# A change to a kernel

A Trainium2 kernel in raw Bass. Each change is traced through the code before it is run; then its result is given, and at the end why.

## The inputs

From the reference program:

~~~python
D_MODEL = 1024
BATCH = 1
SEQ = 512
DEPTH = 2
PLE_DIM = 256
HEAD_DIM = 64
CHUNK = 128
A_HEADS = 4
A_WIDTH = A_HEADS * HEAD_DIM
B_HEADS = 6
B_WIDTH = B_HEADS * HEAD_DIM
RET_THETA = 10000.0
C_HEADS = 6
C_KV_HEADS = 2
C_GROUP = C_HEADS // C_KV_HEADS
C_WIDTH = C_HEADS * HEAD_DIM
C_KV_WIDTH = C_KV_HEADS * HEAD_DIM
WINDOW = 128
ROPE_THETA = 500000.0
ROPE_DIM = HEAD_DIM // 4
MIX_WIDTH = A_WIDTH + B_WIDTH + C_WIDTH
IN_SIZES = (A_WIDTH, A_WIDTH, B_WIDTH, B_WIDTH, B_WIDTH, B_WIDTH, C_WIDTH, C_KV_WIDTH, C_KV_WIDTH)
IN_WIDTH = 2 * A_WIDTH + 4 * B_WIDTH + C_WIDTH + 2 * C_KV_WIDTH
D_FF = ((8 * D_MODEL + 3 * 256 - 1) // (3 * 256)) * 256
EPS = 1e-6
NEG_INF = -1e30
kernel_name = 'hymba_style_gmlp_retention_swa_hybrid'
_drawn_inputs = setup_inputs
def setup_inputs(seed: int = 0) -> dict:
    key = jax.random.key(seed)
    ks = jax.random.split(key, 19)
    f32 = jnp.float32
    def nrm(k, shape, scale):
        return jax.random.normal(k, shape, f32) * scale
    def gain(k, shape):
        return 1.0 + 0.1 * jax.random.normal(k, shape, f32)
    return {
        'x': nrm(ks[0], (BATCH, SEQ, D_MODEL), 1.0),
        'p': nrm(ks[1], (DEPTH, BATCH, SEQ, PLE_DIM), 1.0),
        'norm_mix_pre': gain(ks[2], (DEPTH, D_MODEL)),
        'w_in': nrm(ks[3], (DEPTH, D_MODEL, IN_WIDTH), D_MODEL ** -0.5),
        'gmlp_ln_w': gain(ks[4], (DEPTH, A_WIDTH)),
        'gmlp_ln_b': nrm(ks[5], (DEPTH, A_WIDTH), 0.02),
        'gmlp_ws': nrm(ks[6], (DEPTH, A_HEADS, CHUNK, CHUNK), CHUNK ** -0.5),
        'gmlp_bs': 1.0 + nrm(ks[7], (DEPTH, A_HEADS, CHUNK), 0.1),
        'ret_gn_w': gain(ks[8], (DEPTH, B_WIDTH)),
        'attn_sinks': nrm(ks[9], (DEPTH, C_HEADS), 0.5),
        'w_out': nrm(ks[10], (DEPTH, MIX_WIDTH, D_MODEL), MIX_WIDTH ** -0.5),
        'norm_mix_post': gain(ks[11], (DEPTH, D_MODEL)),
        'norm_ffn_pre': gain(ks[12], (DEPTH, D_MODEL)),
        'w_ffn_in': nrm(ks[13], (DEPTH, D_MODEL, 2 * D_FF), D_MODEL ** -0.5),
        'w_ffn_out': nrm(ks[14], (DEPTH, D_FF, D_MODEL), D_FF ** -0.5),
        'norm_ffn_post': gain(ks[15], (DEPTH, D_MODEL)),
        'w_ple_gate': nrm(ks[16], (DEPTH, D_MODEL, D_MODEL), D_MODEL ** -0.5),
        'w_ple_proj': nrm(ks[17], (DEPTH, PLE_DIM, D_MODEL), PLE_DIM ** -0.5),
        'ple_norm': gain(ks[18], (DEPTH, D_MODEL)),
    }
def setup_inputs(seed=0):
    import zlib
    import numpy as np
    out = dict(_drawn_inputs(seed))
    spreads = {}
    factors = {'gmlp_ln_b': 6.022, 'attn_sinks': 3.251}
    for name, (base, spread) in spreads.items():
        noise = np.random.default_rng([zlib.crc32(name.encode()), seed]).standard_normal(out[name].shape)
        drawn = base * np.exp(spread * noise) if base else spread * noise
        out[name] = jnp.asarray(drawn.astype(out[name].dtype))
    for name, factor in factors.items():
        out[name] = (out[name] * factor).astype(out[name].dtype)
    return out
~~~

## The kernel

This version passes the check below. Parts that the changes do not touch are left out, as marked.

~~~python
import numpy as np
import concourse.bass as bass
from concourse import mybir
F32 = mybir.dt.float32
F32R = mybir.dt.float32r
BF16 = mybir.dt.bfloat16
I32 = mybir.dt.int32
ALU = mybir.AluOpType
ACT = mybir.ActivationFunctionType
AX = mybir.AxisListType
P = 128
D = 1024
S = 512
TILES = S // P
KD = D // P
HD = 64
A_HEADS = 4
B_HEADS = 6
C_HEADS = 6
BW = B_HEADS * HD
AW = A_HEADS * HD
FF = 2816
FCH = FF // P
PLE = 256
EPS = 1e-6
NEG = -1e30
SLOTS = 3
PLAIN = 3
RAWS = 5
PIECE = 1024
GROUPS = {
# ... lines 32 to 39 left out
GNAMES = list(GROUPS)
def plan_strips():
    strips = []
    for g, (_, width) in GROUPS.items():
        n = 1 if width == 256 else 2
        strips += [("in", g, i) for i in range(n)]
    strips += [("out", None, i) for i in (3, 2, 1, 0)]
    strips += [("ffn", None, j) for j in range(FCH)]
    strips += [("fo", None, i) for i in range(FCH // 2)]
    strips += [("ple", None, 0)]
    return strips
STRIPS = plan_strips()
NS = len(STRIPS)
SIDX = {s: i for i, s in enumerate(STRIPS)}
F0 = SIDX[("ffn", None, 0)]
FO0 = SIDX[("fo", None, 0)]
FAST = range(PLAIN, FCH)
NF = len(FAST)
LAST = FCH - 1
def slot_of(g):
    layer, s = divmod(g, NS)
    return (layer * (NS - NF + 1) + (s if s < FO0 else s - NF + 1)) % SLOTS
def plan_products():
    order = []
    for j in FAST:
        order += [(1, j), (5, j), (6, j)]
        order += [(7, j - 1)] if j > PLAIN else []
        order += [(3, j), (2, j)]
        order += [(4, j - 1)] if j > PLAIN else []
    return order + [(7, LAST), (4, LAST)]
PRODUCTS = plan_products()
OPERANDS = ["A11", "A12", "S1", "S3", "A22", "S2", "S4"]
LEFT = {1: "A11", 2: "A12", 3: "S4", 4: "A22", 5: "S1", 6: "S2", 7: "S3"}
RIGHT = {1: (0, 0), 2: (1, 0), 3: (1, 1)}
GATE = [1, 5, 6, 3, 7, 2, 4]
GLEFT = {1: "A11", 2: "A12", 3: "S4", 4: "A22", 5: "S1", 6: "S2", 7: "S3"}
GRIGHT = {1: "B11", 2: "B21", 3: "B22", 4: "T4", 5: "T1", 6: "T2", 7: "T3"}
USED_BY = {left: p for p, left in LEFT.items()}
COMBOS = ["S1", "S2", "S4", "S3"]
LOWS = ["A11", "S1", "S2", "S4"]
def plan_mixers():
    at = {}
    def put(u, *e):
        at.setdefault(u, []).append(e)
# ... lines 84 to 97 left out
def plan_schedule(depth):
# ... lines 99 to 102 left out
    layer = 0
    def add(*e, lay=None):
        ev.append((layer if lay is None else lay, e))
    def mm(strip, m, lay=None):
        add("mm", strip, m, lay=lay)
    def close(strip):
        add("conv", SIDX[strip] + SLOTS)
# ... lines 110 to 131 left out
    for layer in range(depth):
        at = plan_mixers()
# ... lines 134 to 153 left out
        mm(o[1], 2)
        assert not at, at
        mm(o[0], 3)
        close(o[0])
# ... lines 158 to 197 left out
        add("split", 7)
        for i in range(1, len(fo) - 2):
            for m in (2, 3, 0, 1):
                mm(fo[i], m)
# ... lines 202 to 299 left out
ACT_EVAC = ["ckv", "cq", "bv", "a", "bg"]
DVE_EVAC = ["bk", "bq"]
POSTS = ["mix", "ffn", "ple"]
TSTAGES = ["mix", "ffn", "gate"]
# ... lines 304 to 306 left out
    def angles(half, theta):
        inv = (1.0 / (f(theta) ** (np.arange(half, dtype=f) / f(half)))).astype(f)
        a = (pos[:, None] * inv[None, :]).astype(f).reshape(TILES, P, half).transpose(1, 0, 2)
        return np.cos(a).astype(f).reshape(P, -1), np.sin(a).astype(f).reshape(P, -1)
# ... lines 311 to 321 left out
TABLE_COLS = {}
# ... lines 323 to 327 left out
TABLE_W = _at
def build_trunk(nc, depth, x_in, p_t, pre_mix, w_in, ln_w, ln_b, ws_t, bs_t, gn_w, sinks, w_out,
                post_mix, pre_ffn, w_ffn_in, w_ffn_out, post_ffn, w_gate, w_ple, ple_norm,
                table, later, out):
    KB = 1024
    BASE = (nc.sbuf_base + 31) // 32 * 32
    def place(name, shape, dt, kb):
        return nc.alloc_sbuf_tensor_at(name, shape, dt, offset=BASE + int(kb * KB))
# ... lines 336 to 351 left out
    one = place("one", [P, 256], F32, 199)
    two = place("two", [P, 256], F32, 220)
    raw = [place(f"raw{i}", [P, PIECE], F32, (136, 140, 144, 212, 216)[i]) for i in range(RAWS)]
    w_hi = [place(f"w_hi{i}", [P, 2 * PIECE], F32R, 148 + 8 * i) for i in range(SLOTS)]
    w_lo = [place(f"w_lo{i}", [P, 2 * PIECE], F32R, 172 + 8 * i) for i in range(SLOTS)]
    post_w = place("post_w", [P, D], F32, 196)
    mix_col = place("mix_col", [P, KD], F32, 204.21875)
# ... lines 359 to 407 left out
    t1_hi = place("t1_hi", [P, 4, 512], F32R, 212)
    raw_a, low_a = (place(f"{n}_a", [P, 6, 2, 4, P], t, 124)[:, 0:6:5] for n, t in (("raw", F32), ("low", F32R)))
    raw_b, low_b = (place(f"{n}_b", [P, 2, 2, 4, P], t, 116) for n, t in (("raw", F32), ("low", F32R)))
    kept = {5: place("kept5", [P, 2, 512], F32, 132),
            6: place("kept6", [P, 2, 512], F32, 60)}
# ... lines 413 to 417 left out
    p_raw = place("p_raw", [P, 2, S], F32, 68)
    p_hi = place("p_hi", [P, 2, S], F32R, 72)
    p_lo = place("p_lo", [P, 2, S], F32R, 76)
    def T_(name):
        a, b = TABLE_COLS[name]
        return tab[:, a:b]
    tiny_at = [0]
    def small(n):
        a = tiny_at[0]
        tiny_at[0] += n
        return tiny[:, a:a + n]
# ... lines 429 to 454 left out
    banks = [nc.alloc_psum_tensor(f"bank{i}", [P, 512], F32) for i in range(8)]
    sems = {}
    def sem(name):
        sems[name] = nc.alloc_semaphore(name)
        return sems[name]
# ... lines 460 to 467 left out
    pre_w_loaded = sem("pre_w_loaded")
    mix_col_loaded = sem("mix_col_loaded")
    ple_w_loaded = sem("ple_w_loaded")
    p_loaded = sem("p_loaded")
    stored = sem("stored")
    x_first = sem("x_first")
    first_raw = [sem(f"first_raw{i}") for i in range(2)]
    first_hi = sem("first_hi")
    still_zero = sem("still_zero")
    first_lo = sem("first_lo")
    hi_ready = sem("hi_ready")
    lo_ready = sem("lo_ready")
    mm_done = sem("mm_done")
    x_T = sem("x_T")
    h_hi_ready = sem("h_hi_ready")
    h_lo_ready = sem("h_lo_ready")
    post_sq = sem("post_sq")
    post_r = sem("post_r")
    x_new = sem("x_new")
    ple_ready = sem("ple_ready")
    pre_sq = sem("pre_sq")
    pre_r = sem("pre_r")
    xn_ready = sem("xn_ready")
    evac_act = sem("evac_act")
    evac_dve = sem("evac_dve")
    ck_roped = sem("ck_roped")
    cq_roped = sem("cq_roped")
    b_roped = sem("b_roped")
    v_summed = sem("v_summed")
    v_ready = sem("v_ready")
    state_zero = sem("state_zero")
    swa_T = sem("swa_T")
    swa_cT = sem("swa_cT")
    swa_cur = sem("swa_cur")
    swa_S = sem("swa_S")
    swa_prev = sem("swa_prev")
    swa_m = sem("swa_m")
    swa_exp = sem("swa_exp")
    swa_PT = sem("swa_PT")
    swa_PTm = sem("swa_PTm")
    pt_masked0 = sem("pt_masked0")
    pt_copied1 = sem("pt_copied1")
    pt_copied0 = sem("pt_copied0")
    dv_ready = sem("dv_ready")
    swa_o = sem("swa_o")
    swa_yr = sem("swa_yr")
    ret_T = sem("ret_T")
    ret_kqT = sem("ret_kqT")
    ret_sc = sem("ret_sc")
    ret_scm = sem("ret_scm")
    ret_o = sem("ret_o")
    ret_kv = sem("ret_kv")
    ret_state = sem("ret_state")
    ret_oread = sem("ret_oread")
    ret_v = sem("ret_v")
    ret_r = sem("ret_r")
    ret_yr = sem("ret_yr")
    y_T = sem("y_T")
    y_hi_ready = sem("y_hi_ready")
    y_lo_ready = sem("y_lo_ready")
    ws_ready = sem("ws_ready")
    gm_v = sem("gm_v")
    gm_r = sem("gm_r")
    gm_vn = sem("gm_vn")
    gm_mix = sem("gm_mix")
    gm_ya = sem("gm_ya")
    silu_ready = sem("silu_ready")
    prod_ready = sem("prod_ready")
    h_raw_ready = sem("h_raw_ready")
    t_raw = sem("t_raw")
    t_hi = sem("t_hi")
    t_lo = sem("t_lo")
    st_mm = sem("st_mm")
    st_comb = sem("st_comb")
    st_hi = sem("st_hi")
    st_lo = sem("st_lo")
    st_one = sem("st_one")
    st_two = sem("st_two")
    st_five = sem("st_five")
    st_v = sem("st_v")
    st_c12 = sem("st_c12")
    st_c22 = sem("st_c22")
    st_silu1 = sem("st_silu1")
    st_silu2 = sem("st_silu2")
    st_mid1 = sem("st_mid1")
    st_mid2 = sem("st_mid2")
    mid_hi_ready = sem("mid_hi_ready")
    mid_lo_ready = sem("mid_lo_ready")
    p_hi_ready = sem("p_hi_ready")
    p_lo_ready = sem("p_lo_ready")
    last_x = sem("last_x")
# ... lines 559 to 578 left out
    schedule = plan_schedule(depth)
    order_mm = {(layer, *e[1:]): i for i, (layer, e) in enumerate(
        [entry for entry in schedule if entry[1][0] == "mm"])}
    last_use = {layer * NS + SIDX[strip]: i for (layer, strip, _), i in order_mm.items()}
    order_yT = []
    for layer, e in schedule:
        if e[0] in ("swa_yT", "ret_yT", "gmlp_yT"):
            order_yT += [(layer, e)] * (2 if e[0] == "gmlp_yT" else 1)
    def y_count(layer, e):
        return len(order_yT) - order_yT[::-1].index((layer, e))
    order_T = [(layer, *e[1:]) for layer, e in schedule if e[0] == "T"]
    def t_count(layer, stage, m, half=1):
        return 2 * order_T.index((layer, stage, m)) + half + 1
    order_h = [(*t, half) for t in order_T for half in range(2) if t[1] != "gate" or t[2] < 2 or half]
    def h_count(layer, stage, m, half=1):
        return order_h.index((layer, stage, m, half)) + 1
    order_sum = [(layer, e[1]) for layer, e in schedule if e[0] == "gsum"]
    order_hi, order_lo = ([(layer, e[1]) for layer, e in schedule if e[0] == kind] for kind in ("ghi", "glo"))
    def sum_count(layer, name):
        return order_sum.index((layer, name)) + 1
    def hi_count(layer, name):
        return order_hi.index((layer, name)) + 1
    def lo_count(layer, name):
        return order_lo.index((layer, name)) + 1
    def g_count(layer, p, t=1):
        return 2 * (layer * len(GATE) + GATE.index(p)) + t + 1
    def slot_after(layer, strip):
        return slot_of(layer * NS + SIDX[strip])
    FO9, FO10, PLE0 = ("fo", None, FCH // 2 - 2), ("fo", None, FCH // 2 - 1), ("ple", None, 0)
    def fo_used(layer, i):
        return mm_done, used_count(layer * NS + FO0 + i)
    def right(layer, name):
        def four(t):
            return t[:].rearrange("p (k c) -> p k c", k=4)
        a, b, c = (slot_after(layer, s) for s in (FO9, FO10, PLE0))
        if name == "T2":
            hi, lo = four(w_hi[a]), four(w_lo[b])
            return [(hi[:, 2 * i:2 * i + 2, :], t2_sum[i][:], lo[:, 2 * i:2 * i + 2, :]) for i in range(2)]
        return [{"B11": (b11_hi[:], gw[:, 0:4, 0, :], gw_lo[:, 0:4, 0, :]),
                 "T1": (t1_hi[:], t1_sum[:], t1_lo[:]),
                 "B22": (four(w_lo[a]), gw[:, 4:8, 1, :], gw_lo[:, 4:8, 1, :]),
                 "T3": (four(w_hi[b]), gw[:, 0:4, 1, :], gw_lo[:, 0:4, 1, :]),
                 "B21": (b21_hi[:], gw[:, 4:8, 0, :], gw_lo[:, 4:8, 0, :]),
                 "T4": (four(w_hi[c]), four(w_sum[c]), four(w_lo[c]))}[name]]
    def right_at(layer, name, k):
        parts = right(layer, name)
        hi, _, lo = parts[k // 2] if name == "T2" else parts[0]
        k = k % 2 if name == "T2" else k
        return hi[:, k, :], lo[:, k, :]
    def sums(name):
        place_of, half = {"S1": (raw_b, 1), "S2": (raw_a, 0), "S3": (raw_b, 0), "S4": (raw_a, 1)}[name]
        low = low_b if name in ("S1", "S3") else low_a
        cols = slice(S // 2, S) if name in ("S1", "S2") else slice(0, S // 2)
        hi = (h_hi if name in ("S1", "S4") else h_lo)[:, 0:4, cols].rearrange("p k (t c) -> p t k c", t=2)
        return hi, place_of[:, :, half, :, :], low[:, :, half, :, :]
    def left(name, t):
        first, second = slice(t * P, t * P + P), slice(S // 2 + t * P, S // 2 + t * P + P)
        if name[0] == "S":
            return tuple(both[:, t, :, :] for both in sums(name))
        ks = slice(0, 4) if name == "A11" else slice(4, 8)
        cols = second if name == "A22" else first
        return h_hi[:, ks, cols], None, h_lo[:, ks, cols]
    def g_bank(p, t):
        return banks[{5: 0, 3: 0, 1: 2, 6: 2, 7: 2, 4: 2, 2: 4}[p] + t]
    def t_bank(layer, stage, m, half):
        pair = (0, 2, 1, 3)[m] if stage == "mix" and layer else m
        return banks[2 * pair + half]
    def g_block(p):
        return (2 if p in (7, 4) else 0), slice(512, D) if p in (3, 7) else slice(0, 512)
    order_post = [(layer, *e[1:]) for layer, e in schedule if e[0] == "post"]
    def post_count(layer, stage, m):
        return order_post.index((layer, stage, m)) + 1
    def post_used(n):
        layer, stage, m = order_post[n - 1]
        if stage == "ple":
            return ple_ready, layer * TILES + m + 1
        return x_new, x_count(layer, stage, m)
    def x_count(layer, stage, m):
        return layer * 3 * TILES + TSTAGES.index(stage) * TILES + m + 1
    def pre_count(layer, stage, m):
        return layer * 2 * TILES + (TILES if stage == "ffn" else 0) + m + 1
    def xn_count(layer, m):
        return layer * TILES + m + 1
    def mm_count(layer, strip, m):
        return order_mm[(layer, strip, m)] + 1
    def used_count(g):
        return last_use[g] + 1
    def st_count(layer, p, j):
        return layer * len(PRODUCTS) + PRODUCTS.index((p, j)) + 1
    def nth(layer, j):
        return layer * NF + j - PLAIN + 1
    def freed(layer, name, j):
        if j - 2 in FAST:
            return st_mm, st_count(layer, USED_BY[name], j - 2)
        first = OPERANDS.index(name) < 4
        if j == PLAIN:
            return mm_done, used_count(layer * NS + F0)
        return mm_done, used_count(layer * NS + F0 + (1 if first else 2))
    def operand(layer, name, j, n=512):
        i = OPERANDS.index(name)
        g = layer * NS + F0
        if (j - PLAIN) % 2 == 0:
            slot = slot_of(g)
            three = (w_hi[slot], w_lo[slot], w_sum[slot]) if i < 4 else (ext_hi, ext_lo, ext_sum)
        else:
            slot = slot_of(g + (1 if i < 4 else 2))
            three = w_hi[slot], w_lo[slot], w_sum[slot]
        c = slice(i % 4 * 512, i % 4 * 512 + n)
        return [t[:, c] for t in three]
    def st_bank(p, j):
        return banks[{1: 0, 2: 0, 5: 2, 3: 2, 6: 4, 7: 4, 4: 4}[p] + j % 2]
    def mid_hi(k):
        if k < 4:
            half = (h_hi, h_lo)[k // 2]
            return half[:, k % 2 * 2:k % 2 * 2 + 2, S // 2:S]
        if k < 12:
            return (h_hi[:, k, :] if k < 8 else h_lo[:, k - 4, :]).rearrange("p (h t) -> p h t", h=2)
        return mid_T[:, k - 12, :].rearrange("p (h t) -> p h t", h=2)
    def mid_free(layer, k):
        if k < 4:
            return mm_done, used_count(layer * NS + F0 + PLAIN - 1)
        return st_mm, st_count(layer, 2, LAST) if k < 12 else st_count(layer, 4, LAST)
    def group_final(gname):
        n = 1 if GROUPS[gname][1] == 256 else 2
        return ("in", gname, n - 1)
    def evac(layer, gname, m):
        if gname in ACT_EVAC:
            return evac_act, layer * 4 * len(ACT_EVAC) + 4 * ACT_EVAC.index(gname) + m + 1
        return evac_dve, layer * 4 * len(DVE_EVAC) + 4 * DVE_EVAC.index(gname) + m + 1
    def pieces(g):
        layer, (kind, name, i) = g // NS, STRIPS[g % NS]
        def view(w, k0, kn, c0, cn):
            return w[layer, k0 * P:(k0 + kn) * P, c0:c0 + cn].rearrange("(k p) c -> p k c", p=P)
        if kind == "in":
            c0, width = GROUPS[name]
            kn = KD // (1 if width == 256 else 2)
            return [view(w_in, i * kn + j * kn // 2, kn // 2, c0, width) for j in range(2)]
        if kind == "ffn":
            return [view(w_ffn_in, 0, KD, j * FF + i * P, P) for j in range(2)]
        w = {"out": w_out, "fo": w_ffn_out, "ple": w_ple}[kind]
        return [view(w, 2 * i + j, 1, 0, D) for j in range(2)]
    def piece_size(g):
        kind, name, _ = STRIPS[g % NS]
        return GROUPS[name][1] * (4 if GROUPS[name][1] == 256 else 2) if kind == "in" else PIECE
    QUARTERS = [slice(q * D // 4, (q + 1) * D // 4) for q in range(4)]
    def ends(layer, m):
        return layer == depth - 1 and m == TILES - 1
    def halves_of(layer, p, t):
        if p == 4 and t and layer == depth - 1:
            return slice(0, 256), slice(256, 512)
        return (slice(0, 512),)
    def in_parts(g, j):
        kind, name, i = STRIPS[g % NS]
        n = piece_size(g)
        if kind == "out" and 2 <= 2 * i + j < 5:
            return [(slice(0, n), gn_col[:, 2 * i + j - 2:2 * i + j - 1])]
        if kind != "in":
            return [(slice(0, n), None)]
        width = GROUPS[name][1]
        kn = n // width
        k0 = (i * 2 + j) * kn
        return [(slice(k * width, (k + 1) * width), mix_col[:, k0 + k:k0 + k + 1]) for k in range(kn)]
    def swa_bank(c, g):
        return banks[4 + 2 * (c % 2) + g]
    def ret_y_bank(c):
        return banks[7] if c < TILES - 1 else banks[5]
    with nc.Block() as block:
        @block.sync
        def _(sp):
            def load_x(m):
                sp.dma_start(x[:, m, :], x_in[m * P:(m + 1) * P, :]).then_inc(x_loaded[m], 16)
# ... lines 750 to 752 left out
            for g in range(depth * NS):
# ... lines 754 to 779 left out
                n = piece_size(g)
                for j, view in enumerate(pieces(g)):
                    q = 2 * g + j
                    if q >= RAWS:
# ... lines 784 to 812 left out
            for m in range(TILES - 1):
                sp.wait_ge(x_new, x_count(depth - 1, "gate", m))
                sp.dma_start(out[m * P:(m + 1) * P, 0:512], x[:, m, 0:512]).then_inc(stored, 16)
            for q, cols in enumerate(QUARTERS[0:2]):
                sp.wait_ge(last_x, q + 1)
                sp.dma_start(out[S - P:S, cols], x[:, TILES - 1, cols]).then_inc(stored, 16)
            sp.wait_ge(stored, 16 * (TILES + 3))
        @block.tensor
        def _(pe):
            def mm3(out_ap, a_hi, a_lo, b_hi, b_lo, start, stop):
                pe.matmul(out_ap, a_hi, b_hi, start=start, stop=False, skip_group_check=True)
                pe.matmul(out_ap, a_hi, b_lo, start=False, stop=False, skip_group_check=True)
                return pe.matmul(out_ap, a_lo, b_hi, start=False, stop=stop, skip_group_check=True)
            def ts(m):
                return slice(m * P, (m + 1) * P)
            def mm_in(layer, g, strip, m):
                _, name, i = strip
                width = GROUPS[name][1]
                n = 1 if width == 256 else 2
                kn = KD // n
                if i == 0:
                    gi = GNAMES.index(name)
                    if gi:
                        pe.wait_ge(*evac(layer, GNAMES[gi - 1], m))
                    else:
                        pe.wait_ge(h_lo_ready, h_count(layer, "mix", m, 0))
                hi = w_hi[slot_of(g)][:, 0:kn * width].rearrange("p (k c) -> p k c", k=kn)
                lo = w_lo[slot_of(g)][:, 0:kn * width].rearrange("p (k c) -> p k c", k=kn)
                for k in range(kn):
                    if g == 0 and m == 0 and k == 6:
                        transposes(0, "mix", 1)
                    if name == "ckv" and k == 4:
                        pe.wait_ge(h_lo_ready, h_count(layer, "mix", m))
                    if g == 0 and k % 4 < 3:
                        pe.wait_ge(first_lo, k - k // 4 + 1)
                    elif g == 0:
                        pe.wait_ge(lo_ready, k // 4 + 1)
                    elif k % (kn // 2) == 0:
                        pe.wait_ge(lo_ready, 2 * g + 1 + k // (kn // 2))
                    kk = i * kn + k
                    last = mm3(banks[m][:, 0:width], h_hi[:, kk, ts(m)], h_lo[:, kk, ts(m)],
                               hi[:, k, :], lo[:, k, :], kk == 0, kk == KD - 1)
                return last
            def mm_rows(a_hi, a_lo, k0, g, m, first, final):
                for k in range(2):
                    for half in range(2):
                        c = slice(k * D + half * 512, k * D + half * 512 + 512)
                        last = mm3(banks[2 * m + half][:, :], a_hi[:, k0 + k, ts(m)], a_lo[:, k0 + k, ts(m)],
                                   w_hi[slot_of(g)][:, c], w_lo[slot_of(g)][:, c],
                                   first and k == 0, final and k == 1)
                return last
            def mm_ffn(layer, g, strip, m):
                j = strip[2]
                cols = slice(m * S // 2, (m + 1) * S // 2)
                for part in range(2):
                    pe.wait_ge(lo_ready, 2 * g + part + 1)
                    for k in range(KD):
                        if part == 0 and k % 4 == 0:
                            pe.wait_ge(h_lo_ready, h_count(layer, "ffn", max(2 * m + 1, j), k // 4))
                        c = slice(part * PIECE + k * P, part * PIECE + (k + 1) * P)
                        last = mm3(banks[2 * (j % 4) + part][:, cols], w_hi[slot_of(g)][:, c],
                                   w_lo[slot_of(g)][:, c], h_hi[:, k, cols], h_lo[:, k, cols],
                                   k == 0, k == KD - 1)
                return last
            def mm_fo(g, i, m):
                for k in range(2):
                    kk = 2 * i + k
                    t = slice(m % 2 * P, m % 2 * P + P)
                    for half in range(2):
                        c = slice(k * D + half * 512, k * D + half * 512 + 512)
                        last = mm3(banks[2 * m + half][:, :], mid_hi(kk)[:, m // 2, t], mid_lo[:, kk, ts(m)],
                                   w_hi[slot_of(g)][:, c], w_lo[slot_of(g)][:, c], kk == 0, kk == FCH - 1)
                return last
            def product(layer, p, j):
                n = nth(layer, j)
                g = layer * NS + F0 + j
                if p == 1:
                    if j >= PLAIN + 2:
                        pe.wait_ge(st_silu1, n - 2)
                    else:
                        pe.wait_ge(prod_ready, layer * PLAIN + 1)
                elif p == 5:
                    if j >= PLAIN + 2:
                        pe.wait_ge(st_silu2, n - 2)
                    else:
                        pe.wait_ge(prod_ready, layer * PLAIN + 2)
                elif p == 6:
                    if j >= PLAIN + 2:
                        pe.wait_ge(st_mid1, n - 2)
                    else:
                        pe.wait_ge(prod_ready, layer * PLAIN + 3)
                elif p == 3:
                    pe.wait_ge(st_five, n)
                elif p == 2:
                    pe.wait_ge(st_one, n)
                elif p == 7:
                    pe.wait_ge(st_c12, n)
# ... lines 910 to 920 left out
                for k in range(4):
                    if p < 4:
                        a, b = RIGHT[p]
                        cols = slice(b * S // 2, (b + 1) * S // 2)
                        r_hi, r_lo = h_hi[:, 4 * a + k, cols], h_lo[:, 4 * a + k, cols]
                    else:
                        i = {5: 0, 6: 1, 7: 2, 4: 3}[p]
                        r_hi, r_lo = T_hi[:, i, k, :], T_lo[:, i, k, :]
                    c = slice(k * P, (k + 1) * P)
                    last = mm3(st_bank(p, j)[:, 0:256], hi[:, c], lo[:, c], r_hi, r_lo,
                               k == 0 and p in (1, 5, 6), k == 3)
                last.then_inc(st_mm, 1)
            def gate_product(layer, p, tiles):
# ... lines 934 to 946 left out
                for t in tiles:
                    hi, _, lo = left(GLEFT[p], t)
                    parts = halves_of(layer, p, t)
                    if len(parts) == 2:
                        pe.wait_ge(g_aside, 1)
                        for i, cols in enumerate(parts):
                            for k in range(4):
                                r_hi, r_lo = right_at(layer, GRIGHT[p], k)
                                last = mm3((g_bank(p, t), banks[7])[i][:, cols], hi[:, k, :], lo[:, k, :],
                                           r_hi[:, cols], r_lo[:, cols], False, k == 3)
                            last.then_inc((g_first, g_mm)[i], 1)
                        continue
                    for k in range(4):
                        r_hi, r_lo = right_at(layer, GRIGHT[p], k)
                        last = mm3(g_bank(p, t)[:, :], hi[:, k, :], lo[:, k, :], r_hi, r_lo,
                                   k == 0 and p in (1, 5), k == 3)
                    last.then_inc(g_mm, 1)
            def block_of(layer, strip, m):
                g = layer * NS + SIDX[strip]
                kind, _, i = strip
                if kind not in ("in", "ffn"):
                    pe.wait_ge(lo_ready, 2 * (g + 1))
                if kind == "in":
                    last = mm_in(layer, g, strip, m)
                elif kind == "out":
                    if i == 3:
                        if m < 2:
                            pe.wait_ge(*evac(layer, GNAMES[-1], 2 * m + 1))
                        if m == 2:
                            pe.wait_ge(y_lo_ready, y_count(layer, ("ret_yT", 3)))
                    need = {2: ("ret_yT", m), 3: ("swa_yT", m), 1: ("ret_yT", m), 0: ("gmlp_yT",)}[i]
                    if m == 3:
                        need = ("gmlp_yT",)
                    pe.wait_ge(y_lo_ready, y_count(layer, need))
                    last = mm_rows(y_hi, y_lo, 2 * i, g, m, i == 3, i == 0)
                elif kind == "ffn":
                    if m == 0 and i < 2:
                        pe.wait_ge(h_raw_ready, 4 * layer + 2 * i + 2)
                    elif m == 0:
                        pe.wait_ge(t_raw, 8 * layer + 2)
                    last = mm_ffn(layer, g, strip, m)
                elif kind == "fo":
                    if i == 0 and m < 3:
                        pe.wait_ge((st_silu1, st_silu2, st_mid1)[m], nth(layer, LAST))
                    pe.wait_ge(mid_lo_ready, layer * FCH + 2 * i + 2)
                    last = mm_fo(g, i, m)
                elif kind == "ple":
                    pe.wait_ge(h_lo_ready, h_count(layer, "gate", m))
                    pe.wait_ge(h_copied, layer * TILES + m + 1)
                    pe.wait_ge(p_lo_ready, layer + 1)
                    last = mm_rows(p_hi, p_lo, 0, g, m, True, True)
                last.then_inc(mm_done, 1)
            def transposes(layer, stage, m):
                src = x[:, m, :]
                if stage == "gate":
                    pe.wait_ge(x_new, x_count(layer, "ffn", m))
                elif stage == "mix" and layer == 0:
                    pe.wait_ge(x_loaded[m] if m else x_first, 16)
                elif stage == "mix":
                    pe.wait_ge(x_new, x_count(layer - 1, "gate", m))
                    if m % 2 == 0:
                        pe.wait_ge(g_sig, 8 * (layer - 1) + 6 + m)
                else:
                    n = xn_count(layer, m)
                    src = xn[(n - 1) % 2][:, :]
                for half in range(2):
                    if half and (layer, stage, m) == (0, "mix", 0):
                        pe.wait_ge(x_loaded[0], 16)
                    if stage == "ffn":
                        pe.wait_ge(xn_ready, 2 * n - 1 + half)
                    for k in range(4):
                        kk = 4 * half + k
                        last = pe.transpose(t_bank(layer, stage, m, half)[:, k * P:(k + 1) * P],
                                            src[:, kk * P:(kk + 1) * P], T_("ident"))
                    last.then_inc(x_T, 1)
            def rows(g):
                return slice(HD * g, HD * (g + 1))
            def run_in(n):
                for _ in range(n):
                    pe.matmul(banks[7][:, :], still[:, 0:P], still[:, :], start=True, stop=True, skip_group_check=True)
            pe.wait_ge(still_zero, 1)
            run_in(9)
            pe.wait_ge(ident_loaded, 16)
            for layer, e in schedule:
                kind = e[0]
                if kind == "mm":
                    if (layer, *e) == (0, "mm", STRIPS[0], 0):
                        run_in(4)
                    block_of(layer, e[1], e[2])
                elif kind == "T" and (layer, *e) != (0, "T", "mix", 1):
                    transposes(layer, e[1], e[2])
                elif kind == "step":
                    j = e[1]
                    for p, i in PRODUCTS[PRODUCTS.index((1, j)):PRODUCTS.index((1, j + 1) if j < LAST else (7, LAST))]:
                        product(layer, p, i)
                elif kind == "last7":
# ... lines 1043 to 1058 left out
                elif kind in ("swa_cur", "swa_prev"):
# ... lines 1060 to 1069 left out
                    for j in range(3):
                        for g in range(2):
                            last = pe.matmul(swa_bank(c, g)[:, j * P:(j + 1) * P],
                                             cT[rows(g), j, ts(c)], cT[rows(g), 3, ts(k0)],
                                             start=True, stop=True, skip_group_check=True)
                    last.then_inc(swa_cur if kind == "swa_cur" else swa_prev, 1)
                elif kind == "swa_PT":
# ... lines 1077 to 1082 left out
                elif kind == "swa_o":
# ... lines 1084 to 1088 left out
                    for hh in range(C_HEADS):
                        o = swa_bank(c, 0)[:, hh * (HD + 1):(hh + 1) * (HD + 1)]
                        g = hh // 3
                        if c:
                            pe.matmul(o, ptu[c % 2][:, hh, :], cv[:, c - 1, g, :], start=True, stop=False,
                                      skip_group_check=True)
                        last = pe.matmul(o, ptl[c % 2][:, hh, :], dv[:, c % 2, g, :] if c else cv[:, 0, g, :],
                                         start=(c == 0), stop=True, skip_group_check=True)
                    last.then_inc(swa_o, 1)
                elif kind == "swa_yT":
# ... lines 1099 to 1105 left out
                elif kind == "ret_T":
# ... lines 1107 to 1111 left out
                    else:
                        pe.wait_ge(y_lo_ready, y_count(layer, ("swa_yT", 2)))
                    for i, src in enumerate((bk, bq)):
                        for j in range(3):
                            last = pe.transpose(banks[4 + i][:, j * P:(j + 1) * P],
                                                src[:, c, j * P:(j + 1) * P], T_("ident"))
                    last.then_inc(ret_T, 1)
                elif kind == "ret_sc":
                    c = e[1]
                    pe.wait_ge(ret_kqT, layer * TILES + c + 1)
                    for j in range(3):
                        for g in range(2):
                            last = pe.matmul(banks[4 + g][:, j * P:(j + 1) * P], kqT[rows(g), 0, j, :],
                                             kqT[rows(g), 1, j, :], start=True, stop=True,
                                             skip_group_check=True)
                    last.then_inc(ret_sc, 1)
                elif kind == "ret_o":
# ... lines 1129 to 1133 left out
                    for j in range(3):
                        if c:
                            pe.matmul(banks[4][:, j * P:(j + 1) * P], kqT[:, 1, j, :], state[:, j, :],
                                      start=True, stop=False, skip_group_check=True)
                        for g in range(2):
                            cols = slice(j * P + g * HD, j * P + (g + 1) * HD)
                            last = pe.matmul(banks[4][:, cols], scm[:, g, j, :], bv[:, c, cols],
                                             start=(c == 0), stop=True, skip_group_check=True)
                    last.then_inc(ret_o, 1)
                    if c < TILES - 1:
                        for j in range(3):
                            last = pe.matmul(banks[5][:, j * P:(j + 1) * P], bk[:, c, j * P:(j + 1) * P],
                                             bv[:, c, j * P:(j + 1) * P], start=True, stop=True,
                                             skip_group_check=True)
                        last.then_inc(ret_kv, 1)
                elif kind == "ret_yT":
# ... lines 1150 to 1159 left out
                elif kind == "gmlp_mix":
# ... lines 1161 to 1163 left out
                    for hh in range(A_HEADS):
                        col = (hh % 2) * TILES * HD
                        last = pe.matmul(banks[6 + hh // 2][:, col:col + TILES * HD], wsT[:, hh, :],
                                         vn[:, :, hh * HD:(hh + 1) * HD], start=True, stop=True,
                                         skip_group_check=True)
                    last.then_inc(gm_mix, 1)
                elif kind == "gmlp_yT":
# ... lines 1171 to 1177 left out
        def _(act):
# ... lines 1179 to 1183 left out
            def y_split(layer, e, bank, dst):
                n = y_count(layer, e)
                act.wait_ge(y_T, n)
                act.activation(dst, bank, ACT.Copy).then_inc(y_hi_ready, 1)
            def conv(g, both=(0, 1)):
# ... lines 1189 to 1199 left out
                for j in both:
# ... lines 1201 to 1207 left out
                    if j == 0 and STRIPS[g % NS] == ("out", None, 2):
                        act.wait_ge(params_loaded, 16 * 5 * (g // NS + 1))
                    for i, (cols, col) in enumerate(in_parts(g, j)):
                        if q < 2 and i:
                            last.then_inc(first_hi, 1)
                        if q < 2 and i == 2:
                            act.wait_ge(raw_loaded[q], 16)
                        last = act.activation(w_hi[slot_of(g)][:, j * n + cols.start:j * n + cols.stop],
                                              raw[q % RAWS][:, cols], ACT.Copy,
                                              scale=1.0 if col is None else col)
                    last.then_inc(hi_ready, 1)
            squares = [0, 0]
            def after_squares():
                if squares[0]:
                    act.wait_ge(pre_sq, squares[0])
                if squares[1]:
                    act.wait_ge(post_sq, squares[1])
# ... lines 1225 to 1240 left out
            def split_T(layer, stage, m, halves=(0, 1)):
                for half in halves:
                    dst = h_hi[:, 4 * half:4 * half + 4, m * P:(m + 1) * P]
                    act.wait_ge(x_T, t_count(layer, stage, m, half))
                    src = t_bank(layer, stage, m, half)[:, :].rearrange("p (k t) -> p k t", k=4)
                    act.activation(dst, src, ACT.Copy).then_inc(h_hi_ready, 1)
            def copy_T(layer, m):
                if m < 2:
                    act.wait_ge(lo_ready, 2 * (layer * NS + SIDX[PLE0]) + 2)
                raw_m = raw_a[:, m, :, :, :] if m < 2 else raw_b[:, m - 2, :, :, :]
                for half in range(2):
                    act.wait_ge(x_T, t_count(layer, "gate", m, half))
                    last = act.activation(raw_m[:, half, :, :],
                                          banks[2 * m + half][:, :].rearrange("p (k t) -> p k t", k=4), ACT.Copy)
                last.then_inc(h_copied, 1)
# ... lines 1256 to 1276 left out
            def hi_gate(layer, j):
                q = 2 * (layer * NS + F0 + j)
                act.wait_ge(raw_loaded[q % RAWS], 16 * (q // RAWS + 1))
                act.wait_ge(*freed(layer, "A12", j))
                act.activation(operand(layer, "A11", j, 2 * 512)[0], raw[q % RAWS][:, :],
                               ACT.Copy).then_inc(hi_ready, 1)
            def hi_up(layer, j):
                q = 2 * (layer * NS + F0 + j) + 1
                act.wait_ge(raw_loaded[q % RAWS], 16 * (q // RAWS + 1))
                act.wait_ge(*freed(layer, "A22", j))
                act.activation(operand(layer, "A22", j)[0], raw[q % RAWS][:, 512:1024],
                               ACT.Copy).then_inc(hi_ready, 1)
            def hi_combo(layer, name, j):
                act.wait_ge(st_comb, 4 * (nth(layer, j) - 1) + COMBOS.index(name) + 1)
                hi, _, whole = operand(layer, name, j)
                act.activation(hi, whole, ACT.Copy).then_inc(st_hi, 1)
            for layer, e in schedule:
# ... lines 1294 to 1388 left out
                elif kind == "post":
# ... lines 1390 to 1407 left out
                    if stage == "ffn" and m == 0:
                        act.wait_ge(p_loaded, 16 * (layer + 1))
                        act.activation(p_hi[:], p_raw[:], ACT.Copy).then_inc(p_hi_ready, 1)
                elif kind == "pre":
                    pre(layer, e[1], e[2])
# ... lines 1413 to 1537 left out
            def step(ins):
                steps[0] += 1
                ins.then_inc(pool_step, 1)
                pool.wait_ge(pool_step, steps[0])
# ... lines 1542 to 1634 left out
            def done(ins, signal):
                counts[signal.name] = counts.get(signal.name, 0) + 1
                ins.then_inc(signal, 1)
                return signal, counts[signal.name]
            def landed(token):
                if token:
                    dve.wait_ge(*token)
            def step(ins):
                landed(done(ins, dve_step))
            def heads(ap, n):
                return ap.rearrange("p (h d) -> p h d", h=n)
# ... lines 1646 to 1669 left out
            def pre(layer, m):
                n = pre_count(layer, "ffn", m)
                dve.wait_ge(pre_r, n)
                if xn_count(layer, m) > 2:
                    lay, r = divmod(xn_count(layer, m) - 3, TILES)
                    dve.wait_ge(x_T, t_count(lay, "ffn", r))
                dve.wait_ge(pre_w_loaded, 16 * (layer + 1))
                for c in (slice(0, 512), slice(512, D)):
                    done(dve.scalar_tensor_tensor(out=xn[(xn_count(layer, m) - 1) % 2][:, c], in0=x[:, m, c],
                                                  scalar=r_pre[n % 2], in1=pre_w[:, c],
                                                  op0=ALU.mult, op1=ALU.mult), xn_ready)
# ... lines 1681 to 1693 left out
            def rope_part(buf, n, m, signal):
                xr = heads(buf, n)[:, :, 0:16].rearrange("p h (s d) -> p h s d", s=2)
                ar = rope_a[:, 0:16 * n].rearrange("p (h s d) -> p h s d", h=n, s=2)
                br = rope_b[:, 0:16 * n].rearrange("p (h s d) -> p h s d", h=n, s=2)
                landed(spent.get("rope"))
                cos = T_("scos")[:, m * 8:(m + 1) * 8][:, None, None, :].to_broadcast([P, n, 2, 8])
                sin = T_("ssin")[:, m * 8:(m + 1) * 8][:, None, None, :].to_broadcast([P, n, 2, 8])
                dve.tensor_tensor(ar, xr, cos, ALU.mult)
                step(dve.tensor_tensor(br, xr, sin, ALU.mult))
                dve.tensor_tensor(xr[:, :, 0, :], ar[:, :, 0, :], br[:, :, 1, :], ALU.subtract)
                spent["rope"] = done(dve.tensor_tensor(xr[:, :, 1, :], ar[:, :, 1, :], br[:, :, 0, :], ALU.add), signal)
            def y_split(layer, e, bank, hi, lo):
                dve.wait_ge(y_hi_ready, y_count(layer, e))
                done(dve.tensor_tensor(lo, bank, hi.bitcast(F32), ALU.subtract), y_lo_ready)
            def mask3(ap):
                return ap[:, None, :].to_broadcast([P, 3, P])
# ... lines 1710 to 1712 left out
            def split_T(layer, stage, m, halves=(0, 1)):
                for half in halves:
                    src = t_bank(layer, stage, m, half)[:, :].rearrange("p (k t) -> p k t", k=4)
                    hi = h_hi[:, 4 * half:4 * half + 4, m * P:(m + 1) * P]
                    lo = h_lo[:, 4 * half:4 * half + 4, m * P:(m + 1) * P]
                    dve.wait_ge(h_hi_ready, h_count(layer, stage, m, half))
                    done(dve.tensor_tensor(lo, src, hi.bitcast(F32), ALU.subtract), h_lo_ready)
# ... lines 1720 to 1753 left out
            def lo_op(layer, name):
                dve.wait_ge(g_hi, hi_count(layer, name))
                for hi, whole, low in ([sums(name)] if name[0] == "S" else right(layer, name)):
                    last = dve.tensor_tensor(low, whole, hi.bitcast(F32), ALU.subtract)
                done(last, g_lo)
            combos = {}
            def differences(layer, p, part):
                cols = slice(p * P, (p + 1) * P)
                top, low = (banks[4 + 2 * p + i][:, :].rearrange("p (k t) -> p k t", k=4) for i in range(2))
                t1, t2, t3, t4 = (T_sum[:, i, :, cols] for i in range(4))
                if part:
                    landed(combos["T2"])
                    done(dve.tensor_tensor(t3, t2, h_raw[:, 0, :, cols], ALU.subtract), t_raw)
                    done(dve.tensor_tensor(t4, h_raw[:, 1, :, cols], t2, ALU.subtract), t_raw)
                    return
                dve.wait_ge(h_raw_ready, 4 * layer + 2 * p + 2)
                landed(done(dve.tensor_tensor(t1, top, h_raw[:, 0, :, cols], ALU.subtract), t_raw))
                combos["T2"] = done(dve.tensor_tensor(t2, low, t1, ALU.subtract), t_raw)
# ... lines 1772 to 1787 left out
            def lo_combo(layer, name, j):
                dve.wait_ge(st_hi, 4 * (nth(layer, j) - 1) + COMBOS.index(name) + 1)
                if name in ("S1", "S2"):
                    landed(combos["S2" if name == "S1" else "S4"])
                hi, lo, whole = operand(layer, name, j)
                done(dve.tensor_tensor(lo, whole, hi.bitcast(F32), ALU.subtract),
                     lo_ready if name == "S3" else st_lo)
            def lo_gate(layer, j):
                q = 2 * (layer * NS + F0 + j)
                dve.wait_ge(hi_ready, q + (1 if j == PLAIN else 0))
                hi, lo, _ = operand(layer, "A11", j, 2 * 512)
                done(dve.tensor_tensor(lo, raw[q % RAWS][:, :], hi.bitcast(F32), ALU.subtract), st_lo)
            def lo_up(layer, j):
                q = 2 * (layer * NS + F0 + j) + 1
                dve.wait_ge(hi_ready, q + (2 if j < LAST else 1))
                hi, lo, _ = operand(layer, "A22", j)
                done(dve.tensor_tensor(lo, raw[q % RAWS][:, 512:1024], hi.bitcast(F32), ALU.subtract), lo_ready)
            def mid1(layer, j):
                dve.wait_ge(st_mm, st_count(layer, 4, j))
                dve.wait_ge(st_silu1, nth(layer, j))
                done(dve.tensor_tensor(mid[:, j, 0:256], silu_g[:, j % 2 * 256:j % 2 * 256 + 256],
                                       st_bank(4, j)[:, 0:256], ALU.mult), st_mid1)
            def c22(layer, j):
                dve.wait_ge(st_mm, st_count(layer, 7, j))
                dve.wait_ge(st_five, nth(layer, j))
                combos["C22"] = done(dve.tensor_tensor(five[j % 2][:], st_bank(7, j)[:, 0:256], five[j % 2][:],
                                                       ALU.add), st_c22)
            def mid2(layer, j):
                dve.wait_ge(st_silu2, nth(layer, j))
                landed(combos["C22"])
                done(dve.tensor_tensor(mid[:, j, 256:512], silu_u[:], five[j % 2][:], ALU.mult), st_mid2)
# ... lines 1819 to 2103 left out
_ORDER = ["x_in", "p_t", "pre_mix", "w_in", "ln_w", "ln_b", "ws_t", "bs_t", "gn_w", "sinks", "w_out",
          "post_mix", "pre_ffn", "w_ffn_in", "w_ffn_out", "post_ffn", "w_gate", "w_ple", "ple_norm",
          "table", "later"]
def kernel(x, p, norm_mix_pre, w_in, gmlp_ln_w, gmlp_ln_b, gmlp_ws, gmlp_bs, ret_gn_w, attn_sinks,
# ... lines 2108 to 2127 left out
    for name in _ORDER:
        a = np.ascontiguousarray(values[name])
        arrays[f"in_{name}"] = a
        args.append(nc.dram_tensor(f"in_{name}", a.shape, mybir.dt.from_np(a.dtype), kind="ExternalInput").ap())
    out = nc.dram_tensor("out", [S, D], F32, kind="ExternalOutput").ap()
# ... lines 2133 to 2136 left out
~~~

## The check

Each version is built for the chip and then run in the instruction-level simulator with its race detector on. The run must end, and the outputs must be finite and agree with the reference within bounds. A version can fail by a data race, a semaphore race, a deadlock, NaN or inf, wrong values, a read of memory that it has not written, or a refusal by the build. The simulator fills memory that was never written with NaN and refuses most reads of bytes that still belong to an earlier tile.

## Change 1, to the kernel above

~~~diff
--- before.py
+++ after.py
@@ -861,6 +861,19 @@
                                    w_hi[slot_of(g)][:, c], w_lo[slot_of(g)][:, c],
                                    first and k == 0, final and k == 1)
                 return last
+            def mm_halves(a_hi, a_lo, g, m):
+                top, low = slice(0, HD), slice(HD, P)
+                terms = [(k, a, w) for k in range(2) for a, w in ((a_hi, w_hi), (a_hi, w_lo), (a_lo, w_hi))]
+                for swap in range(2):
+                    for i, (k, a, w) in enumerate(terms):
+                        for half in (1, 0) if swap else (0, 1):
+                            r = low if half ^ swap else top
+                            c = slice(k * D + half * 512, k * D + half * 512 + 512)
+                            half_bank = banks[2 * m + half]
+                            last = pe.matmul(half_bank[:, :], a[r, k, ts(m)], w[slot_of(g)][r, c],
+                                             start=not swap and i == 0, stop=swap == 1 and i == len(terms) - 1,
+                                             skip_group_check=True)
+                return last
             def mm_ffn(layer, g, strip, m):
                 j = strip[2]
                 cols = slice(m * S // 2, (m + 1) * S // 2)
@@ -994,7 +1007,7 @@
                     pe.wait_ge(h_lo_ready, h_count(layer, "gate", m))
                     pe.wait_ge(h_copied, layer * TILES + m + 1)
                     pe.wait_ge(p_lo_ready, layer + 1)
-                    last = mm_rows(p_hi, p_lo, 0, g, m, True, True)
+                    last = mm_halves(p_hi, p_lo, g, m)
                 last.then_inc(mm_done, 1)
             def transposes(layer, stage, m):
                 src = x[:, m, :]
~~~

### Trace

1. The diff, hunk by hunk.
 - Hunk 1 adds `mm_halves(a_hi, a_lo, g, m)`. It issues TensorE matmuls over partition ranges 0:64 and 64:128 into `banks[2 * m]` and `banks[2 * m + 1]`, reading `w_hi`/`w_lo` of `slot_of(g)`.
 - Hunk 2 changes the "ple" branch of `block_of`: `mm_rows(p_hi, p_lo, 0, g, m, True, True)` becomes `mm_halves(p_hi, p_lo, g, m)`. The three waits before it and `last.then_inc(mm_done, 1)` stay.

2. Shapes and bounds. `p_hi` and `p_lo` are `[P, 2, S]`, and `a[r, k, ts(m)]` gives 64 partitions by 128 columns for k = 0, 1 and m = 0..3. The weight slice `w[slot_of(g)][r, c]` gives 64 partitions by 512 columns. The largest c is 1*1024 + 512 : 2048, exactly the width `2 * PIECE`. The output is `[128, 512]` F32, one whole 2 KiB bank. Both operands use the same `r`, so stationary and moving start on the same partition, 0 or 64, and both are allowed row positions. Output partitions start at 0. Operands stay F32R on both sides. Legality closes.

3. Do the terms add up to the same product? `terms` has six entries: for k = 0, (p_hi, w_hi), (p_hi, w_lo), (p_lo, w_hi), then the same for k = 1.
 - swap = 0: half 0 gives `half ^ swap` = 0, so top; half 1 gives 1, so low. Bank 2m gets six products over rows 0:64, and bank 2m+1 gets six over rows 64:128.
 - swap = 1: half 1 gives 0, top; half 0 gives 1, low. Bank 2m+1 gets the six top products and bank 2m the six low ones.
 Each bank receives 12 half-depth products, the same sum as six full-depth ones. The columns follow `half`, not the row range, so columns 0:512 stay in bank 2m and columns 512:1024 in bank 2m+1. The values are right.

4. Do the flags keep the accumulation whole? `start` holds for swap = 0, i = 0, once for bank 2m (top) and once for bank 2m+1 (low). Each clears its own bank over all four quadrants, since the output has 128 partitions. Every later matmul has `start=False` and meets set bits. `stop` holds for swap = 1, i = 5, once in each bank; the skill page on PSUM says it has no observable effect. No second start clears a running group.

5. Are the inputs written first, and is the reader released at the right point? `pe.wait_ge(p_lo_ready, layer + 1)` covers `p_lo`, which follows `p_hi`. `pe.wait_ge(lo_ready, 2 * (g + 1))`, for kinds other than "in" and "ffn", covers both weight pieces, all 128 partitions. `h_lo_ready` and `h_copied` close the readers of the gate transposes in banks 2m and 2m+1. The increment sits on the final issued matmul (swap = 1, i = 5, half 0, low, bank 2m). The one before it is the top matmul into bank 2m+1. The Trainium skill's TensorE page states that matmuls complete in program order even across row tiles, so one increment on the last covers both. `mm_done` still rises by one per block, and `order_mm` does not change.

6. The remaining question is which matmuls may overlap inside the array. A 64-row operand uses only half the row groups. The same TensorE page says matmuls on distinct row groups run concurrently, starting about 4 ns apart. For m = 0 the stream is, as (rows, bank):
 - swap 0, i = 0: (top, 0), (low, 1)
 - swap 0, i = 1: (top, 0), (low, 1)
 - middle, swap 0, i = 3: (top, 0), (low, 1)
 - swap 0, i = 5: (top, 0), (low, 1)
 - swap 1, i = 0: (top, 1), (low, 0)
 - swap 1, i = 5: (top, 1), (low, 0).
 Within each pair the row tiles differ and so do the banks. Between pairs of one swap value, the top tile always has one bank and the low tile the other. Those places are clean.

7. What happens at the turn from swap 0 to swap 1? The last matmul of swap 0 is `half = 1`: rows 64:128, bank 1. The next issued has `for half in (1, 0)`: `half = 1`, `half ^ swap` = 0, rows 0:64, bank 1. So two consecutive matmuls target the same bank and the same four quadrants from different row tiles. The top matmul can start once the preceding top one, into bank 0, leaves its row groups, while the low matmul that began slightly later is still streaming 512 columns into bank 1.

8. Could something close this overlap? No wait stands between the two in `mm_halves`; the loop contains only `pe.matmul`. Only queue order holds them. The skill's PSUM page says two TensorE writes from different row tiles of one tiling mode into one bank × quadrant raise the collision error, measured at four or more fp32 columns per matmul; here there are 512. It also quotes the vendor that synchronization between such writes is up to software. In-order start and completion does not stop an overlap in time. The second pair has the same exposure: (low, 0) at swap 1, i = 0 follows (top, 0) from swap 0, i = 5, with no completion wait between.

9. A comparison with the other row-split code tests this reading. `swa_cur` uses `swa_bank(c, g)` with `rows(g)`, and `ret_sc` uses `banks[4 + g]` with `rows(g)`: each row group has its own bank throughout the block. The new helper gives each bank both row groups, changing over without a wait.

10. The pattern repeats for m = 1, 2, 3 on banks 2..7 and in both layers, eight blocks in all. Block to block, (low, 2m) is followed by (top, 2m+2), a different bank, so no conflict is added there. `conv` is partly left out, but it concerns slot filling, which keeps the same `mm_done` counts.

11. Weighing: shapes, sums, start flags and the completion count close. The fault met first is the unordered pair of row-tile writes into `banks[1]` at the swap turn of the first ple block, present on every schedule because the issue order is fixed. The uncertainty left is whether the race detector treats row tiles of one engine as concurrent. The forecast is a PSUM bank conflict between two TensorE writes.

Verdict before the run: it fails with a data race (chance of passing: 19 in 100).

### Result

The version failed with a data race.

~~~text
PsumBankConflict: PSUM bank conflict (core 0): PE WRITE(bank1) and the earlier PE WRITE(bank1) both use PSUM bank 1, partitions 0-31, and nothing orders them: the earlier instruction is PE instruction #3631 and engine PE is only synchronized with PE instructions through #3575. PSUM collision: two Tensor Engine matmuls from different row tiles (stationary operands at SBUF partitions 64 and 0, tiling mode 64x128) write the same PSUM bank quadrant (partitions 0-127 and 0-127) without ordering. The PE array runs different row tiles of one tiling mode concurrently; on trn2 this is NRT error 1004 (PSUM_COLLISION) at 4 or more fp32 columns per matmul and silently wrong sums at 1-2 columns.
Prior Instruction I-4940 :  PE Matmult out=[dt.float32@bank1_set:[[512, 128], [1, 512]]] in=[dt.float32r@w_hi2_77_set+132608:[[2048, 64], [1, 512]], dt.float32r@p_lo_152_set+66048:[[1024, 64], [1, 128]]] start_tensor_calc=False stop_tensor_calc=False tile_size=(64, 128) tile_position=(64, 0) 
Current Instruction I-4941 :  PE Matmult out=[dt.float32@bank1_set:[[512, 128], [1, 512]]] in=[dt.float32r@w_hi2_77_set+512:[[2048, 64], [1, 512]], dt.float32r@p_hi_151_set:[[1024, 64], [1, 128]]] start_tensor_calc=False stop_tensor_calc=False tile_size=(64, 128) tile_position=(0, 0) 
~~~

## Trying a fix

Steps 7 and 8 found it: I-4940 (p_lo, tile (64, 0)) ends swap 0, and I-4941 (p_hi, tile (0, 0)) opens swap 1, both on bank1. `for swap in range(2):` needs a completion wait at its turn, which also orders the pair on `banks[2 * m]`.

~~~diff
--- before.py
+++ after.py
@@ -557,4 +557,5 @@
     p_lo_ready = sem("p_lo_ready")
     last_x = sem("last_x")
+    halves_turn = sem("halves_turn")
     gw_loaded = [sem(f"gw_loaded{i}") for i in range(2)]
     h_copied = sem("h_copied")
@@ -862,8 +863,13 @@
                                    first and k == 0, final and k == 1)
                 return last
+            turns = [0]
             def mm_halves(a_hi, a_lo, g, m):
                 top, low = slice(0, HD), slice(HD, P)
                 terms = [(k, a, w) for k in range(2) for a, w in ((a_hi, w_hi), (a_hi, w_lo), (a_lo, w_hi))]
                 for swap in range(2):
+                    if swap:
+                        turns[0] += 1
+                        last.then_inc(halves_turn, 1)
+                        pe.wait_ge(halves_turn, turns[0])
                     for i, (k, a, w) in enumerate(terms):
                         for half in (1, 0) if swap else (0, 1):
~~~

The increment sits on the last low matmul of swap 0. Matmuls complete in order, so the wait covers both banks before either changes row tile. The running count reaches 8 over two layers whatever the block order, and each increment follows the previous wait. `mm_done` is untouched. The risks are one more semaphore against a partly hidden total and a later fault that the conflict masked; both look small. Chance of passing: 91 in 100.

The patched version passed the check.

The run confirms that one completion wait at the turn of `swap` removes the conflict and that the added semaphore fits; the patched version was not run on a chip. The patch cures the fault. It gives up the overlap of the two row tiles across that turn, once per block, and keeps the paired halves within each pass. The printed lines show no other place that needs mending.

## Why change 1 failed

The deciding rule is in the Trainium skill's PSUM page and in the message: row tiles of one tiling mode run concurrently, and two of them may not write one bank × quadrant unordered. A chip would be harmed: the writes are 512 columns wide, and that page gives error 1004 from 4 fp32 columns. Before the change, the `mm_rows` call used all 128 partitions, so it had no separate row tiles.

The trace in hindsight. The forecast was right, and by the real cause. Step 7 decided it. Recounted, the reported offsets agree: 132608 = 64 × 2048 + 1536 (k = 1, `half` = 1), and 66048 = 64 × 1024 + 512 (k = 1, m = 0).

Step 10's "(low, 2m) is followed by (top, 2m+2)" rests on the left-out order of the ple blocks, but its conclusion does not: within a layer, any other ple block writes another pair of banks. The doubt in step 11, whether the checker treats row tiles of one engine as concurrent, is settled: it does. The second pair in step 8, on bank 0, is not named by the message; it is likely exposed too, and the patched version orders it with the same wait.

To carry over. When a matmul is split into row tiles, check each place where a write from one row tile follows a write from another into the same PSUM bank and quadrant. If the two are in one tiling mode, something must order the later write after the earlier matmul's completion; queue order alone does not prevent the overlap.
